# A change to a kernel

A Trainium2 kernel in Tile. Each change is traced through the code before it is run; then its result is given, and at the end why.

## The inputs

From the reference program:

~~~python
D_MODEL = 1024
BATCH = 1
SEQ = 512
DEPTH = 1
DEC_BATCH = 1
DEC_SEQ = 2048
PAST_LEN = 128
D_MIX = D_MODEL
D_A = D_MIX // 2
N_HEADS_A = 4
HEAD_A = D_A // N_HEADS_A
CHUNK_A = 128
D_B = D_MIX - D_A
N_HEADS_B = 4
HEAD_V_B = D_B // N_HEADS_B
D_K_B = D_B // 2
HEAD_K_B = D_K_B // N_HEADS_B
GATE_RANK = 16
GATE_NORMALIZER = 16.0
CHUNK_B = 64
EPS = 1e-6
SPLITS = [D_A, D_A, D_A, D_K_B, D_K_B, D_B, D_B, GATE_RANK, GATE_RANK]
D_IN = sum(SPLITS)
kernel_name = "hybrid_gmlp_gla_bidir_encoder"
_first_inputs = setup_inputs
_narrow_inputs = setup_inputs
_drawn_inputs = setup_inputs
def setup_inputs(seed: int = 0) -> dict:
    key = jax.random.key(seed)
    ks = jax.random.split(key, 16)
    f32 = jnp.float32
    nrm = lambda k, shape, scale: jax.random.normal(k, shape, f32) * scale
    return {
        "x_prompt": nrm(ks[0], (BATCH, SEQ, D_MODEL), 1.0),
        "x_sample": nrm(ks[1], (DEC_BATCH, DEC_SEQ, D_MODEL), 1.0),
        "norm_pre": 1.0 + nrm(ks[2], (DEPTH, D_MODEL), 0.02),
        "w_in": nrm(ks[3], (DEPTH, D_MODEL, D_IN), D_MODEL ** -0.5),
        "w_sp": nrm(ks[4], (DEPTH, N_HEADS_A, CHUNK_A, CHUNK_A), 0.5 * CHUNK_A ** -0.5),
        "b_sp": 1.0 + nrm(ks[5], (DEPTH, N_HEADS_A, CHUNK_A), 0.02),
        "g_v_a": 1.0 + nrm(ks[6], (DEPTH, D_A), 0.02),
        "w_gk_fwd": nrm(ks[7], (DEPTH, GATE_RANK, D_K_B), GATE_RANK ** -0.5),
        "b_gk_fwd": nrm(ks[8], (DEPTH, D_K_B), 0.01),
        "w_gk_bwd": nrm(ks[9], (DEPTH, GATE_RANK, D_K_B), GATE_RANK ** -0.5),
        "b_gk_bwd": nrm(ks[10], (DEPTH, D_K_B), 0.01),
        "g_norm_b": 1.0 + nrm(ks[11], (DEPTH, HEAD_V_B), 0.02),
        "w_out": nrm(ks[12], (DEPTH, D_MIX, D_MODEL), D_MIX ** -0.5),
        "norm_post": 1.0 + nrm(ks[13], (DEPTH, D_MODEL), 0.02),
    }
def setup_inputs(seed=0):
    import zlib
    import numpy as np
    out = dict(_first_inputs(seed))
    spreads = {}
    factors = {'b_sp': 33.92,
     'g_v_a': 63.549,
     'b_gk_fwd': 29.659,
     'b_gk_bwd': 27.66,
     'g_norm_b': 19.428,
     'norm_post': 11.011}
    for name, (base, spread) in spreads.items():
        noise = np.random.default_rng([zlib.crc32(name.encode()), seed]).standard_normal(out[name].shape)
        drawn = base * np.exp(spread * noise) if base else spread * noise
        out[name] = __import__('jax').numpy.asarray(drawn.astype(out[name].dtype))
    for name, factor in factors.items():
        out[name] = (out[name] * factor).astype(out[name].dtype)
    return out
def setup_inputs(seed=0):
    out = dict(_narrow_inputs(seed))
    wider = {'b_sp': 5.27, 'g_v_a': 5.45, 'g_norm_b': 5.3, 'norm_post': 3.1}
    for name, times in wider.items():
        mean = out[name].mean()
        out[name] = (mean + times * (out[name] - mean)).astype(out[name].dtype)
    return out
def setup_inputs(seed=0):
    import zlib
    import numpy as np
    out = dict(_drawn_inputs(seed))
    spreads = {}
    factors = {}
    for name, (base, spread) in spreads.items():
        noise = np.random.default_rng([zlib.crc32(name.encode()), seed]).standard_normal(out[name].shape)
        drawn = base * np.exp(spread * noise) if base else spread * noise
        out[name] = __import__('jax').numpy.asarray(drawn.astype(out[name].dtype))
    for name, factor in factors.items():
        out[name] = (out[name] * factor).astype(out[name].dtype)
    return out
~~~

## The kernel

This version passes the check below. Parts that the changes do not touch are left out, as marked.

~~~python
from contextlib import ExitStack
import concourse.bass as bass
import concourse.tile as tile
from concourse import bass_isa, mybir
from concourse._compat import with_exitstack
from concourse.masks import make_identity
F32 = mybir.dt.float32
F32R = mybir.dt.float32r
F16 = mybir.dt.float16
I32 = mybir.dt.int32
AF = mybir.ActivationFunctionType
ALU = mybir.AluOpType
AX = mybir.AxisListType
P = 128
D = 1024
KC = 8
BT = 512
NB = 5
H = 4
DK = 64
EPS = 1e-6
GN = 16.0
COL_U, COL_V, COL_Z, COL_Q, COL_VB, COL_ZB, COL_LR = 0, 512, 1024, 1536, 2048, 2560, 3072
XS = 1024.0
# ... lines 25 to 30 stand in the diff
                         w_out, norm_post, y_prompt, y_sample):
    nc = tc.nc
    PSUM = bass.MemoryType.PSUM
    cp = ctx.enter_context(tc.tile_pool(name="const", bufs=1))
    wp = ctx.enter_context(tc.tile_pool(name="wpool", bufs=7))
    hp = ctx.enter_context(tc.tile_pool(name="hpool", bufs=2))
    bp = ctx.enter_context(tc.tile_pool(name="big", bufs=3))
    xp = ctx.enter_context(tc.tile_pool(name="xpool", bufs=2))
    tp = ctx.enter_context(tc.tile_pool(name="temps", bufs=1))
    sp = ctx.enter_context(tc.tile_pool(name="small", bufs=3))
    dp = ctx.enter_context(tc.tile_pool(name="scratch", bufs=1, space=bass.MemoryType.DRAM))
    pj = ctx.enter_context(tc.tile_pool(name="ps_proj", bufs=2, space=PSUM))
    pt = ctx.enter_context(tc.tile_pool(name="ps_tr", bufs=2, space=PSUM))
    psx = ctx.enter_context(tc.tile_pool(name="ps_sc", bufs=1, space=PSUM))
    po = ctx.enter_context(tc.tile_pool(name="ps_out", bufs=2, space=PSUM))
    def xrows(t, n):
        if t < 512:
            return x_prompt[0, t:t + n, :]
        return x_sample[0, t - 512:t - 512 + n, :]
    def yrows(t, n):
        if t < 512:
            return y_prompt[0, t:t + n, :]
        return y_sample[0, t - 512:t - 512 + n, :]
    scr = [dp.tile([P, 4, 5, BT], F32, name=f"scr{b}", tag=f"scr{b}") for b in range(NB)]
    ident = cp.tile([P, P], F32, name="ident")
    make_identity(nc, ident)
    neghalf = cp.tile([P, 4], F32, name="neghalf")
# ... lines 58 to 72 stand in the diff
    ones1 = cp.tile([1, P], F32, name="ones1")
    nc.vector.memset(ones1, 1.0)
    early, mains, aux, late = [], [], [], []
    def step(tasks, rev=False):
        for g in list(reversed(tasks) if rev else tasks):
            if next(g, "end") == "end":
                tasks.remove(g)
    def slot(main=None, new=(), first=(), mrev=False, tiny=(), pre=(), bg=()):
        early.extend(first)
        aux.extend(new)
        for name in tiny:
# ... lines 84 to 88 left out
        step(aux)
        for name, n in bg:
            prep(name, n)
        if main is not None:
            mains.append(main)
            next(main)
        flush()
    hT = [None] * NB
    def x_square(xt, junk, name):
        ms = sp.tile([P, 1], F32, name=f"xms{name}", tag="xms", bufs=4)
        nc.scalar.activation(junk, xt, AF.Square, accum_out=ms)
        return ms
    def x_scale(ms):
        nc.vector.tensor_scalar(ms, ms, 1.0 / (D * XS * XS), EPS / (XS * XS), op0=ALU.mult, op1=ALU.add)
        nc.gpsimd.tensor_tensor(ms, ms, neghalf[:, 0:1], op=ALU.pow)
        return ms
    def x_split(b, i, xs, xt, ms):
        nc.scalar.activation(xs[:, 0, :], xt, AF.Copy, scale=ms)
        nc.vector.scalar_tensor_tensor(xs[:, 1, :], xt, ms, xs[:, 0, :], op0=ALU.mult, op1=ALU.subtract)
# ... lines 108 to 110 left out
    def g_xprep(b, i, brief=False):
        xt = xp.tile([P, D], F32, name=f"x{b}_{i}", tag="x")
        nc.sync.dma_start(out=xt, in_=xrows(b * BT + i * P, P))
        yield
        xs = xp.tile([P, 2, D], F16, name=f"xs{b}_{i}", tag="x")
        ms = x_scale(x_square(xt, xs[:, 0, :], f"{b}_{i}"))
        if not brief:
            yield
        x_split(b, i, xs, xt, ms)
        yield
        if i == 0:
            hT[b] = hp.tile([P, KC, 2, BT], F16, name=f"hT{b}", tag="hT")
        x_transpose(b, i, xs)
    def x0_diag(i, ms):
        d = tp.tile([P, P], F32, name=f"xdia{i}", tag="S")
        nc.gpsimd.tensor_scalar(d, ident, ms, None, op0=ALU.mult)
        return d
    def x0_transpose(i, xt, d=None):
        trs = []
        for j in range(2):
            pool, tag = (pt, "tr") if i % 2 == 0 else (pj, "pj")
            tr = pool.tile([P, 4, P], F32, name=f"xtr{i}_{j}", tag=tag)
            for k in range(4):
                xk = xt[:, (4 * j + k) * P:(4 * j + k + 1) * P]
                if d is None:
                    nc.tensor.transpose(tr[:, k, :], xk, ident)
                else:
                    nc.tensor.matmul(tr[:, k, :], lhsT=xk, rhs=d, start=True, stop=True)
            trs.append(tr)
        return trs
    def x0_hi(i, trs):
        for j in range(2):
            nc.scalar.activation(hT[0][:, 4 * j:4 * j + 4, 0, i * P:(i + 1) * P], trs[j], AF.Copy)
    def x0_lo(i, trs, j):
        nc.vector.tensor_tensor(hT[0][:, 4 * j:4 * j + 4, 1, i * P:(i + 1) * P], trs[j],
                                hT[0][:, 4 * j:4 * j + 4, 0, i * P:(i + 1) * P], op=ALU.subtract)
    def row_bound(mx, name, by, m1=None):
        nc.vector.scalar_tensor_tensor(mx, mx, TINY, by, op0=ALU.max, op1=ALU.mult)
        if m1 is None:
            m1 = sp.tile([P, 1], F32, name=f"m1_{name}", tag="s_m1", bufs=2)
        nc.vector.tensor_reduce(m1, mx, axis=AX.X, op=ALU.max)
        return m1
    def g_pow2(m1, name, bank):
        n = m1.shape[1]
        def turn():
            for j in range(n):
                nc.tensor.transpose(bank[0:1, j * P:(j + 1) * P], m1[:, j:j + 1], ident)
        late.append(turn)
        yield "hold"
        m2 = sp.tile([1, n], F32, name=f"m2_{name}", tag="s_m21", bufs=2)
        nc.vector.tensor_reduce(m2, bank[0:1, 0:n * P].rearrange("o (n p) -> o n p", p=P), axis=AX.X, op=ALU.max)
        late.append(lambda: nc.tensor.matmul(bank[:, 256:256 + n], lhsT=ones1, rhs=m2, start=True, stop=True))
        yield "hold"
        e = sp.tile([P, n], F32, name=f"e_{name}", tag="s_e", bufs=3)
        nc.vector.tensor_scalar(e.bitcast(I32), bank[:, 256:256 + n].bitcast(I32), 0x7F800000, None,
                                op0=ALU.bitwise_and)
        yield e
    def flush():
# ... lines 169 to 180 stand in the diff
    def split_k(hi, lo, r, s):
        nc.scalar.activation(hi, r, AF.Copy, scale=s)
        nc.vector.scalar_tensor_tensor(lo, r, s, hi, op0=ALU.mult, op1=ALU.subtract)
    raws, rawt, W, EV, EVH = {}, {}, {}, {}, {}
    def wload(col, name, halves=(0, 1)):
        if 0 in halves:
            pool, tag = (hp, "hT") if name == "qk" else (wp, "W")
            r = pool.tile([P, KC, 512], F32, name=f"raw_{name}", tag=tag)
            raws[name] = [r[:, k, :] for k in range(KC)]
            rawt[name] = r
        for j in halves:
            nc.sync.dma_start(out=rawt[name][:, 4 * j:4 * j + 4, :], in_=w_rows[:, 4 * j:4 * j + 4, col:col + 512])
    def g_wprep(name):
        r = rawt[name]
        w = wp.tile([P, KC, 2, 512], F16, name=f"w_{name}", tag="W")
        W[name] = w
        if name == "zb":
            mx = sp.tile([P, 5], F32, name=f"mx_{name}", tag="s_mx5", bufs=2)
            nc.scalar.activation(w[:, 0:4, 0, :], r[:, 0:4, :], AF.Abs, accum_out=mx[:, 0:1])
            nc.vector.tensor_reduce(mx[:, 1:5], r[:, 4:8, :], axis=AX.X, op=ALU.max, apply_absolute_value=True)
            m1 = row_bound(mx, name, anp5)
            yield
        else:
            m1 = sp.tile([P, 1], F32, name=f"m1_{name}", tag="s_m1w", bufs=2)
            nc.scalar.activation(w[:, :, 0, :], r, AF.Abs, accum_out=m1)
            yield
            nc.vector.tensor_scalar(m1, m1, TINY, anp1, op0=ALU.max, op1=ALU.mult)
        pool, tag = (pt, "tr") if name in ("zb", "vb") else (psx, "X")
        p2 = g_pow2(m1, name, pool.tile([P, 512], F32, name=f"bank_{name}", tag=tag))
# ... lines 210 to 216 stand in the diff
            yield
    preps = {}
    def prep(name, n):
        if name not in preps:
            preps[name] = g_consts_sp() if name == "sp" else g_wprep(name)
        for _ in range(n):
            next(preps[name], None)
    def load_lr():
        raws["lr"] = tp.tile([P, KC, 32], F32, name="raw_lr", tag="ga")
        nc.sync.dma_start(out=raws["lr"], in_=w_rows[:, :, COL_LR:COL_LR + 32])
    def bound_lr(m1):
        mx = sp.tile([P, KC], F32, name="mx_lr", tag="s_mx", bufs=2)
        nc.vector.tensor_reduce(mx, raws["lr"], axis=AX.X, op=ALU.max, apply_absolute_value=True)
        row_bound(mx, "lr", anp, m1)
    def wprep_lr(e):
        r = raws["lr"]
        nps, EV["lr"] = scales(e, "lr")
        w = cp.tile([P, KC, 64], F16, name="w_lr")
        W["lr"] = w
        nc.vector.tensor_tensor(r, r, nps.rearrange("p (k o) -> p k o", o=1).to_broadcast([P, KC, 32]), op=ALU.mult)
        nc.scalar.activation(w[:, :, 0:32], r, AF.Copy)
        nc.vector.tensor_tensor(w[:, :, 32:64], r, w[:, :, 0:32], op=ALU.subtract)
    C = {}
    def wgs_zero():
        C["wgs"] = tp.tile([P, H, 2, DK], F32, name="wgs", tag="ot")
        nc.gpsimd.memset(C["wgs"], 0.0)
    def load_wgk():
        for d, wgk in enumerate((w_gk_fwd, w_gk_bwd)):
            for j in range(3):
                r0 = 64 * d + 16 * j
                nc.sync.dma_start(out=C["wgs"][r0:r0 + 16, :, d, :], in_=wgk[0].rearrange("r (h d) -> r h d", d=DK))
    def load_consts():
        C["wsp_raw"] = tp.tile([P, H, P], F32, name="wsp_raw", tag="pr")
        nc.sync.dma_start(out=C["wsp_raw"], in_=w_sp[0].rearrange("h i j -> i h j"))
        bgk = C["bgk"] = cp.tile([P, H], F32, name="bgk")
        nc.sync.dma_start(out=bgk[0:64], in_=b_gk_fwd[0].rearrange("(h p) -> p h", p=DK))
        nc.sync.dma_start(out=bgk[64:128], in_=b_gk_bwd[0].rearrange("(h p) -> p h", p=DK))
        bsp = C["bsp"] = cp.tile([P, H, P], F32, name="bsp")
        nc.sync.dma_start(out=bsp, in_=b_sp[0].partition_broadcast(P))
        gv = C["gv"] = cp.tile([P, H], F32, name="gv")
        nc.sync.dma_start(out=gv, in_=g_v_a[0].rearrange("(h p) -> p h", p=P))
        gnorm = C["gnorm"] = cp.tile([P, 1], F32, name="gnorm")
        nc.sync.dma_start(out=gnorm, in_=g_norm_b[0].rearrange("(p o) -> p o", o=1))
    def gate_consts():
        jlec = cp.tile([P, P], F32, name="jlec")
# ... lines 262 to 264 left out
        C["jmask"] = jlec.bitcast(I32).rearrange("p (o c) -> p o c", o=1).to_broadcast([P, H, P])
        C["smask"] = smask = cp.tile([P, 2 * BT], F16, name="smask")
        nc.gpsimd.memset(smask, 1.0)
        nc.gpsimd.memset(smask.rearrange("p (c t) -> p c t", t=P)[:, :, 0:1], 0.0)
        lomask = sp.tile([P, 1], F32, name="lomask", tag="s_m1", bufs=2)
        nc.vector.tensor_reduce(lomask, ident.rearrange("p (d r) -> p d r", r=64)[:, :, 16:32], axis=AX.XY, op=ALU.add)
        wgs = C["wgs"].rearrange("p h g d -> p (h g d)")
        whi = tp.tile([P, 512], F32, name="wg_hi", tag="ob")
        nc.scalar.activation(whi.bitcast(F32R), wgs, AF.Copy)
        nc.vector.tensor_tensor(wgs, wgs, whi, op=ALU.subtract)
        nc.vector.copy_predicated(whi, lomask.bitcast(I32).to_broadcast([P, 512]), wgs)
        wg = C["wg"] = cp.tile([P, H, 2, DK], F32R, name="wg")
# ... lines 277 to 280 left out
    def g_consts_sp():
        m_sp = sp.tile([P, 1], F32, name="m_sp", tag="s_m1", bufs=2)
        nc.vector.tensor_reduce(m_sp, C["wsp_raw"], axis=AX.XY, op=ALU.max, apply_absolute_value=True)
        nc.vector.tensor_scalar(m_sp, m_sp, TINY * TINY, None, op0=ALU.max)
        yield
        p2 = g_pow2(m_sp, "sp", psx.tile([P, 512], F32, name="bank_sp", tag="Y"))
        yield next(p2)
        yield next(p2)
        e_sp = next(p2)
        s_sp = sp.tile([P, 1], F32, name="s_sp", tag="s_inv", bufs=2)
        nc.vector.reciprocal(s_sp, e_sp)
        nc.vector.tensor_scalar(s_sp, s_sp, WS, None, op0=ALU.mult)
        nc.vector.tensor_scalar(C["gv"], C["gv"], e_sp, 1.0 / (WS * VS), op0=ALU.mult, op1=ALU.mult)
        wtr = pt.tile([P, H, P], F32, name="wtr", tag="tr")
        def mm():
            for h in range(H):
                nc.tensor.transpose(wtr[:, h, :], C["wsp_raw"][:, h, :], ident)
        late.append(mm)
        yield
        wspT = C["wspT"] = cp.tile([P, H, 2, P], F16, name="wspT")
# ... lines 301 to 306 stand in the diff
        n = 0
        for k in range(KC):
            for a, c in ((0, 0), (0, 1), (1, 0)):
                nc.tensor.matmul(ps, lhsT=hT[b][:, k, a, i * P:(i + 1) * P], rhs=w[:, k, c, :],
                                 start=(n == 0), stop=(n == 3 * KC - 1))
                n += 1
        return ps
    def proj_ch(b, w, col, name):
        ps = pj.tile([P, 512], F32, name=name, tag="pj")
        n = 0
        for k in range(KC):
            for a, c in ((0, 0), (1, 0), (0, 1)):
                nc.tensor.matmul(ps, lhsT=w[:, k, c, col:col + P], rhs=hT[b][:, k, a, :],
                                 start=(n == 0), stop=(n == 3 * KC - 1))
                n += 1
        return ps
    va = [None] * NB
    vb = [None] * NB
    QE = [None] * NB
    KE = [None] * NB
    lrs = [None] * NB
    ev_v = [None, None]
    def v_gelu(b, i, ps, tag):
        v = tp.tile([P, 512], F32, name=f"vf{b}_{i}", tag=tag)
        for j in range(2):
            hs = slice(256 * j, 256 * (j + 1))
            nc.scalar.activation(v[:, hs], ps[:, hs], AF.Gelu_apprx_tanh, scale=ev_v[j])
        return v
    def v_stats(b, i, v):
        st = sp.tile([P, 6], F32, name=f"vst{b}_{i}", tag="vst")
        nc.vector.bn_stats(st, v)
        mv = sp.tile([P, 2], F32, name=f"vmv{b}_{i}", tag="vmv", bufs=4)
        nc.vector.bn_aggr(mv, st)
        rs = sp.tile([P, 1], F32, name=f"vrs{b}_{i}", tag="vrs", bufs=4)
        nc.vector.tensor_scalar(rs, mv[:, 1:2], 1.0 / (VS * VS), EPS / (VS * VS), op0=ALU.mult, op1=ALU.add)
        nc.gpsimd.tensor_tensor(rs, rs, neghalf[:, 0:1], op=ALU.pow)
        return v, mv, rs
    def v_split(b, i, v, mv, rs):
        if i == 0:
            va[b] = tp.tile([P, 4, 2, 512], F16, name=f"va{b}", tag="va")
        nc.vector.tensor_scalar(v, v, mv[:, 0:1], rs, op0=ALU.subtract, op1=ALU.mult)
        hi, lo = va[b][:, i, 0, :], va[b][:, i, 1, :]
        nc.scalar.activation(hi, v, AF.Copy)
        nc.gpsimd.tensor_tensor(lo, v, hi, op=ALU.subtract)
    def g_v(b, i):
        ps = proj_tok(b, i, W["v"], f"pv{b}_{i}")
        yield
        v = v_stats(b, i, v_gelu(b, i, ps, ("gu", "th")[i % 2]))
# ... lines 355 to 357 left out
    def g_u(b, h):
        pu = proj_ch(b, W["u"], h * P, f"pu{b}_{h}")
        yield
        gus[b, h] = tp.tile([P, BT], F32, name=f"gu{b}_{h}", tag=("gu", "gm", "ga", "gs")[h] if b == 0 else "gu")
        nc.scalar.activation(gus[b, h], pu, AF.Gelu_apprx_tanh, scale=EV["u"])
    def g_z(b, h):
        pz = proj_ch(b, W["z"], h * P, f"pz{b}_{h}")
        yield
        th = tp.tile([P, 4, P], F32, name=f"th{b}_{h}", tag="th")
        t = th.rearrange("p c t -> p (c t)")
        nc.scalar.activation(t, pz, AF.Tanh, scale=EVH["z"])
        nc.vector.scalar_tensor_tensor(t, t, 1.0, pz, op0=ALU.add, op1=ALU.mult)
        nc.gpsimd.tensor_tensor(t, t, gus[b, h], op=ALU.mult)
        sv = pt.tile([P, 4, P], F32, name=f"sv{b}_{h}", tag="tr")
        def mm():
            for i in range(4):
                for n, (a, c) in enumerate(((0, 0), (0, 1), (1, 0))):
                    nc.tensor.matmul(sv[:, i, :], lhsT=va[b][:, i, a, h * P:(h + 1) * P], rhs=C["wspT"][:, h, c, :],
                                     start=(n == 0), stop=(n == 2))
        late.append(mm)
        yield
        t3 = tp.tile([P, 4, P], F32, name=f"t3{b}_{h}", tag="t3")
# ... lines 380 to 385 stand in the diff
    def g_zb(b, i):
        ps = proj_tok(b, i, W["zb"], f"pzb{b}_{i}")
        yield
        th = tp.tile([P, BT], F32, name=f"tb{b}_{i}", tag=TB_TAGS[b][i % len(TB_TAGS[b])])
        nc.scalar.activation(th, ps, AF.Tanh, scale=EVH["zb"])
        nc.vector.scalar_tensor_tensor(th, th, 1.0, ps, op0=ALU.add, op1=ALU.mult)
        yield
        nc.sync.dma_start(out=scr[b][:, i, 2, :], in_=th)
    def g_vb(b, i):
        ps = proj_tok(b, i, W["vb"], f"pvb{b}_{i}")
# ... lines 396 to 398 left out
        nc.scalar.activation(vb[b][:, i, :], ps, AF.Copy, scale=EV["vb"])
    def g_qk(b, c):
        ps = proj_ch(b, W["qk"], c * P, f"pqk{b}_{c}")
        yield
        dst = QE[b] if c < 2 else KE[b]
        s = EVH["qk"] if c < 2 else EV["qk"]
        for hh in range(2):
            h = 2 * (c % 2) + hh
            for d in range(2):
                o = dst[64 * d:64 * d + 64, h, :]
                nc.vector.scalar_tensor_tensor(o, ps[64 * hh:64 * hh + 64, :], s[64 * d:64 * d + 64], o,
                                               op0=ALU.mult, op1=ALU.mult)
# ... lines 411 to 415 left out
    def g_lr(b):
        plr = pt.tile([P, 4, 64], F32, name=f"plr{b}", tag="tr")
        def mm():
            for i in range(4):
                for k in range(KC):
                    for a in range(2):
                        n = 64 if a == 0 else 32
                        nc.tensor.matmul(plr[:, i, 0:n], lhsT=hT[b][:, k, a, i * P:(i + 1) * P],
                                         rhs=W["lr"][:, k, 0:n], start=(k == 0 and a == 0),
                                         stop=(k == KC - 1 and a == 1))
        late.append(mm)
        yield
        t = tp.tile([P, 4, 2, 2, 16], F32, name=f"lrt{b}", tag="gm")
        nc.scalar.activation(t.rearrange("p i a d r -> p i (a d r)"), plr, AF.Copy, scale=EV["lr"])
        l = tp.tile([P, 4, 2, 16], F32, name=f"lrl{b}", tag="ga")
        nc.vector.tensor_tensor(l, t[:, :, 0], t[:, :, 1], op=ALU.add)
        sk = tp.tile([P, 4, 2, 4, 16], F32, name=f"lrk{b}", tag="gs")
# ... lines 433 to 435 left out
        nc.vector.tensor_tensor(sk[:, :, :, 2, :].bitcast(F32R), l, sk[:, :, :, 0, :], op=ALU.subtract)
        if b > 0:
            o = tp.tile([P, 4, P], F32R, name=f"lr{b}", tag="lrs")
            tr = tp.tile([P, 4, P], F32, name=f"lrtr{b}", tag="ot")
            for c in range(4):
                for q in range(4):
                    nc.vector.transpose(out=tr[32 * c:32 * c + 32, :, 32 * q:32 * q + 32],
                                        in_=sk[32 * q:32 * q + 32].rearrange("p i d g r -> p i (d g r)")
                                        [:, :, 32 * c:32 * c + 32])
            nc.scalar.activation(o[0:64], tr[0:64], AF.Copy)
            nc.vector.tensor_copy(o[64:128, :, ::-1], tr[64:128])
            lrs[b] = o
            return
        tr = pt.tile([P, 4, P], F32, name=f"lrtr{b}", tag="tr")
        def tr_mm():
            for i in range(4):
                nc.tensor.transpose(tr[:, i, :], sk[:, i].rearrange("p d g r -> p (d g r)"), ident)
# ... lines 453 to 462 left out
            ps = pt.tile([P, 512], F32, name=f"pg{b}_{h}", tag="tr")
# ... lines 464 to 480 left out
        nc.scalar.activation(A, A, AF.Exp, scale=-1.0)
# ... lines 482 to 501 left out
        nc.scalar.activation(A, M, AF.Exp, scale=-1.0 / GN)
        nc.scalar.activation(M, M, AF.Exp, scale=1.0 / GN)
        abb = ab[:, :, 4 * b:4 * b + 4, :]
        nc.scalar.activation(abb, abb, AF.Exp, scale=-1.0 / GN)
# ... lines 506 to 518 left out
    def g_gla(b, i):
        g = 4 * b + i
        first = g in (0, 4)
        f, r = slice(0, 64), slice(64, 128)
        tk = slice(i * P, (i + 1) * P)
        X = psx.tile([P, H, P], F32, name=f"X{g}", tag="X")
        Y = psx.tile([P, H, P], F32, name=f"Y{g}", tag="Y")
        kt = tp.tile([P, H, P], F32, name=f"kt{g}", tag="kt")
        on_pe = g in PE_TR
        tr = pt.tile([P, H, P], F32, name=f"ktr{g}", tag="tr") if on_pe else None
        def k_transpose(q):
            d = slice(32 * q, 32 * q + 32)
# ... lines 531 to 533 left out
        def mm():
            for h in range(H):
                nc.tensor.matmul(X[:, h, :], lhsT=KE[b][f, h, tk], rhs=QE[b][f, h, tk], start=True, stop=True)
                nc.tensor.matmul(Y[:, h, :], lhsT=KE[b][r, h, tk], rhs=QE[b][r, h, tk], start=True, stop=True)
            if on_pe:
                for h in range(H):
                    nc.tensor.transpose(tr[:, h, :], KE[b][:, h, tk], ident)
        late.append(mm)
# ... lines 542 to 545 left out
        pr = tp.tile([P, H, P], F32, name=f"pr{g}", tag="pr")
        nc.scalar.activation(pr, Y, AF.Copy)
        nc.vector.copy_predicated(pr, C["jmask"], X)
        if on_pe:
            nc.scalar.activation(kt, tr, AF.Copy)
# ... lines 551 to 554 left out
        S = tp.tile([P, H, P], F32, name=f"S{g}", tag="S")
        if first:
            nc.gpsimd.memset(S[f], 0.0)
        else:
            nc.gpsimd.tensor_tensor(S[f], U[f], decay_row(f, g), op=ALU.mult)
# ... lines 560 to 568 left out
        late.append(kv_mm)
        yield
        if first:
            nc.vector.tensor_copy(U[f], kv[f])
        else:
            nc.vector.tensor_tensor(U[f], kv[f], S[f], op=ALU.add)
        nc.scalar.activation(S[r], kv[r], AF.Copy)
        ob = tp.tile([P, H, P], F32, name=f"ob{g}", tag="ob")
        nc.scalar.activation(ob, o, AF.Copy)
        yield
        nc.sync.dma_start(out=scr[b][:, i, 3, :], in_=S)
        nc.sync.dma_start(out=scr[b][:, i, 0, :], in_=ob)
# ... lines 581 to 607 stand in the diff
        g = order[t]
        b, i = g // 4, g % 4
        if t % 3 == 1:
            L = wp.tile([P, 5, 512], F32, name=f"L{g}", tag="W")
        else:
            L = hp.tile([P, 5, 512], F32, name=f"L{g}", tag="hT")
        nc.sync.dma_start(out=L, in_=scr[b][:, i])
        yield
        r = slice(64, 128)
        kvb = L[r, 3, :].rearrange("p (h e) -> p h e", e=P)
        if g in (3, 4 * NB - 1):
            nc.vector.tensor_copy(U[r], kvb)
            nc.vector.memset(kvb, 0.0)
        else:
            tmp = tp.tile([P, H, P], F32, name=f"ub{g}", tag="ga")
            nc.vector.tensor_tensor(tmp[r], U[r], decay_row(r, g), op=ALU.mult)
            if g not in (0, 4):
                nc.vector.tensor_tensor(U[r], tmp[r], kvb, op=ALU.add)
            nc.scalar.activation(kvb, tmp[r], AF.Copy)
        yield
        ps = po.tile([P, H, P], F32, name=f"oi{g}", tag="ok")
        def mm():
            for h in range(H):
                nc.tensor.matmul(ps[:, h, :], lhsT=L[:, 1, h * P:(h + 1) * P], rhs=L[:, 3, h * P:(h + 1) * P],
                                 start=True, stop=True)
        late.append(mm)
        yield
        o = L[:, 0, :].rearrange("p (h e) -> p h e", e=P)
        nc.vector.tensor_tensor(o, o, ps, op=ALU.add)
        sq = tp.tile([P, H, P], F32, name=f"sq{g}", tag="gm")
        ms = sp.tile([P, H], F32, name=f"oms{g}", tag="oms")
        for h in range(H):
# ... lines 640 to 662 stand in the diff
            if t not in outs:
                outs[t] = g_out(t)
            next(outs[t], None)
        return
        yield
# ... lines 668 to 674 stand in the diff
        pss = [ps, psx.tile([P, 512], F32, name="py_end", tag="X") if parts > 1 else None]
# ... lines 676 to 684 stand in the diff
            if t == 0:
                R3["xres"] = tp.tile([P, 2, D], F32, name="xres", tag="va")
            nc.sync.dma_start(out=R3["xres"][:, t % 2, :], in_=xrows(g * P, P))
        yield
        if n == 0:
            ys[g] = (xp.tile([P, D], F32, name=f"y{g}", tag="x"), sp.tile([P, 3], F32, name=f"yms{g}", tag="yms"))
        y, ms = ys[g]
        junk = tp.tile([P, 512], F16, name=f"junk{g}_{n}", tag="gu")
        end = parts > 1
        r = sp.tile([P, 1], F32, name=f"yr{g}", tag="yr") if n else None
        def square(j, cs):
            nc.scalar.activation(junk[:, cs], pss[j][:, cs], AF.Square, accum_out=ms[:, n + j:n + j + 1])
        def weight(j, cs):
            nc.vector.tensor_tensor(y[:, n * 512:(n + 1) * 512][:, cs], pss[j][:, cs], npost[n][:, cs], op=ALU.mult)
# ... lines 699 to 714 stand in the diff
        if not end:
            yield
        c0 = 0
        for w in (384, 384, 256) if end else (512, 512):
            cs = slice(c0, c0 + w)
            c0 += w
            nc.vector.scalar_tensor_tensor(y[:, cs], y[:, cs], r, R3["xres"][:, t % 2, cs], op0=ALU.mult, op1=ALU.add)
            if end:
                nc.sync.dma_start(out=yrows(g * P, P)[:, cs], in_=y[:, cs])
        if not end:
# ... lines 725 to 727 left out
    hT[0] = hp.tile([P, KC, 2, BT], F16, name="hT0", tag="hT")
    W["v"] = wp.tile([P, KC, 2, 512], F16, name="w_v", tag="W")
    x01 = []
    rawv = []
    def load_v(j):
        r = bp.tile([P, KC, 256], F32, name=f"raw_v{j}", tag="big8")
        for k in (0, 4):
            nc.sync.dma_start(out=r[:, k:k + 4, :], in_=w_rows[:, k:k + 4, COL_V + 256 * j:COL_V + 256 * (j + 1)])
        rawv.append(r)
    def load_x(i):
        xt = xp.tile([P, D], F32, name=f"x0_{i}", tag="x")
        nc.sync.dma_start(out=xt, in_=xrows(i * P, P))
        x01.append(xt)
    warm = pj.tile([P, P], F32, name="warm", tag="pj")
    def busy(n):
        for _ in range(n):
            nc.tensor.transpose(warm, ident, ident)
# ... lines 745 to 748 left out
    x23 = bp.tile([P, 2, D], F32, name="x23", tag="big8")
# ... lines 750 to 755 left out
    wload(COL_ZB, "zb")
# ... lines 757 to 761 left out
    def sq0(i):
        return x_square(xs0[i].rearrange("p (k c) -> p k c", c=P), hT[0][:, :, 0, i * P:(i + 1) * P], f"0_{i}")
    def maxv(j, k, n, out):
        nc.vector.tensor_reduce(out, rawv[j][:, k:k + n, :], axis=AX.X, op=ALU.max, apply_absolute_value=True)
    def sumv(j, k, n, out):
        nc.scalar.activation(W["v"][:, k:k + n, 0, 256 * j:256 * (j + 1)], rawv[j][:, k:k + n, :], AF.Abs,
                             accum_out=out)
    pv = [po.tile([P, 512], F32, name="pv0_0", tag="ok"), po.tile([P, 512], F32, name="pv0_1", tag="ok"),
          psx.tile([P, 512], F32, name="pv0_2", tag="X"), psx.tile([P, 512], F32, name="pv0_3", tag="Y")]
    def v0_mm(i, j, *ks):
        cs = slice(256 * j, 256 * (j + 1))
        for k in ks or range(KC):
            for n, (a, c) in enumerate(((0, 0), (0, 1), (1, 0))):
                nc.tensor.matmul(pv[i][:, cs], lhsT=hT[0][:, k, a, i * P:(i + 1) * P], rhs=W["v"][:, k, c, cs],
                                 start=(k == 0 and n == 0), stop=(k == KC - 1 and n == 2))
    def v0_split(j, k, nps):
        cs = slice(256 * j, 256 * (j + 1))
        split_k(W["v"][:, k, 0, cs], W["v"][:, k, 1, cs], rawv[j][:, k, :], nps[:, k:k + 1])
    def x0_scaled(i, ms):
# ... lines 781 to 787 left out
    p2 = g_pow2(row_bound(mx, "v0", anp4), "v0", pv[3])
# ... lines 789 to 811 left out
    m1 = sp.tile([P, 2], F32, name="m1_v1", tag="s_m12", bufs=1)
# ... lines 813 to 815 left out
    mx = sp.tile([P, 5], F32, name="mx_v1", tag="s_mx5", bufs=2)
# ... lines 817 to 820 left out
    t3 = x0_transpose(3, xs0[3])
# ... lines 822 to 825 left out
    row_bound(mx, "v1", anp5, m1[:, 0:1])
    x0_hi(3, t3)
    x0_lo(3, t3, 0)
    x0_lo(3, t3, 1)
    v0_mm(2, 0)
    p2 = g_pow2(m1, "v1", pt.tile([P, 512], F32, name="bank_v1", tag="tr"))
    next(p2)
    flush()
    next(p2)
# ... lines 835 to 837 left out
    e = next(p2)
    nps, ev_v[1] = scales(e[:, 0:1], "v1")
    for k in range(KC):
        v0_split(1, k, nps)
    prep("zb", 1)
# ... lines 843 to 845 left out
    prep("zb", 1)
    flush()
    prep("zb", 1)
# ... lines 849 to 852 left out
    prep("zb", 9)
    v00 = v_gelu(0, 0, pv[0], "gu")
    v0_mm(3, 1)
    vst = [v_stats(0, 0, v00), v_stats(0, 1, v_gelu(0, 1, pv[1], "th"))]
    def g_v0_stats():
        for i in (2, 3):
            vst.append(v_stats(0, i, v_gelu(0, i, pv[i], ("S", "ob")[i - 2])))
# ... lines 860 to 866 left out
    aux.extend([g_v0_split(i) for i in range(4)])
    early.append(g_lr(b))
    slot()
    units = ([g_zb(b, i) for i in range(4)] + [g_vb(b, i) for i in range(4)] + [g_u(b, h) for h in range(H)]
             + [g_qk(b, c) for c in (0, 2, 1, 3)] + [g_z(b, h) for h in range(H)])
    extra = {2: [g_gate_consts()], 8: [g_xprep(1, 0)], 11: [g_xprep(1, 1)], 14: [g_xprep(1, 2)],
             16: [g_gla(b, 0), g_xprep(1, 3)], 18: [g_gla(b, 1)]}
    first = {0: [g_v0_stats()], 4: [g_gates(b)]}
    tiny = {0: ["vb"], 1: ["vb"], 2: ["u"], 3: ["u"], 4: ["qk"], 5: ["qk", "sp"], 6: ["sp"], 9: ["z"], 10: ["z"]}
    pre = {2: [("vb", 4)], 3: [("vb", 5)], 11: [("z", 3)], 12: [("z", 3)], 13: [("z", 3)]}
    plan = {1: [("u", 1)], 3: [("qk", 1)], 4: [("u", 4), ("sp", 1)], 5: [("u", 5)], 6: [("qk", 4)], 7: [("qk", 5)],
            8: [("sp", 1), ("z", 1)], 9: [("sp", 2)]}
    for s, u in enumerate(units):
        slot(u, new=extra.get(s, ()), first=first.get(s, ()), tiny=tiny.get(s, ()), pre=pre.get(s, ()),
# ... lines 881 to 886 stand in the diff
        extra = {}
        gates = {0: [g_lr(b)], 4: [g_gates(b)]}
        if b == 1:
            gates = {3: [g_lr(b)], 6: [g_gates(b)]}
        def at(s, *gens):
            extra.setdefault(s, []).extend(gens)
        chunks = [(b, i, 16 + 2 * i) for i in range(4)]
        if b == 1:
# ... lines 895 to 913 stand in the diff
           3: [S(3), S(2), S(5)], 4: [S(4), S(3), S(4)], 5: [S(4), S(3), S(5), S(6)]}
    for s in range(2 * NT):
        t, n = s // 2, s % 2
        if s in new:
            seq = new[s]
        elif n == 0:
            seq = [S(t + 1), S(t + 2)]
        else:
            seq = [S(t + 2), S(t + 1), S(t + 3), S(t + 4)]
# ... lines 923 to 928 stand in the diff
_INS = ["x_prompt", "x_sample", "norm_pre", "w_in", "w_sp", "b_sp", "g_v_a", "w_gk_fwd", "b_gk_fwd",
        "w_gk_bwd", "b_gk_bwd", "g_norm_b", "w_out", "norm_post"]
_OUTS = [((1, 512, 1024), "float32"), ((1, 2048, 1024), "float32")]
def kernel(**inputs):
    import numpy as _np
    import concourse.bacc as _bacc
    import concourse.tile as _tile
    from concourse import mybir as _mybir
    from concourse.bass_utils import run_bass_kernel_spmd as _run
    nc = _bacc.Bacc("TRN2", target_bir_lowering=False, num_devices=1,
                    dynamic_dma_scratch_size=256)
    arrays, args = {}, []
    for name in _INS:
        a = _np.ascontiguousarray(inputs[name])
        arrays[f"in_{name}_dram"] = a
        args.append(nc.dram_tensor(f"in_{name}_dram", a.shape, _mybir.dt.from_np(a.dtype), kind="ExternalInput").ap())
    for i, (shape, dtype) in enumerate(_OUTS):
        dt = _mybir.dt.from_np(_np.dtype(dtype))
        args.append(nc.dram_tensor(f"out_{i}_dram", shape, dt, kind="ExternalOutput").ap())
# ... lines 948 to 952 left out
~~~

## The check

Each version is built for the chip and then run in the instruction-level simulator with its race detector on. The run must end, and the outputs must be finite and agree with the reference within bounds. A version can fail by a data race, a semaphore race, a deadlock, NaN or inf, wrong values, a read of memory that it has not written, or a refusal by the build. The simulator fills memory that was never written with NaN and refuses most reads of bytes that still belong to an earlier tile. Tile gives a tile its slot at its first write; tiles of one tag take their slots in the order in which the code first writes them, while other ready work may be reordered; a deadlock over slots is found when the kernel is built.

## Change 1, to the kernel above

~~~diff
--- before.py
+++ after.py
@@ -25,6 +25,8 @@
 WS = 16384.0
 VS = 512.0
 TINY = 1e-15
+AS = 2.0 ** -10
+OS = 2.0 ** 14
 @with_exitstack
 def tile_hybrid_gmlp_gla(ctx: ExitStack, tc: tile.TileContext, x_prompt, x_sample, norm_pre, w_in,
                          w_sp, b_sp, g_v_a, w_gk_fwd, b_gk_fwd, w_gk_bwd, b_gk_bwd, g_norm_b,
@@ -58,15 +60,13 @@
     nc.vector.memset(neghalf, -0.5)
     npre = cp.tile([P, KC], F32, name="npre")
     nc.sync.dma_start(out=npre, in_=norm_pre[0].rearrange("(k p) -> p k", p=P))
-    anp = cp.tile([P, KC], F32, name="anp")
+    anps = cp.tile([P, KC + 10], F32, name="anps")
+    anp, anp5, anp1, anp4 = anps[:, 0:8], anps[:, 8:13], anps[:, 13:14], anps[:, 14:18]
     nc.scalar.activation(anp, npre, AF.Abs)
     nc.vector.tensor_scalar(anp, anp, TINY, None, op0=ALU.max)
-    anp5 = cp.tile([P, 5], F32, name="anp5")
     nc.vector.tensor_reduce(anp5[:, 0:1], anp[:, 0:4], axis=AX.X, op=ALU.max)
     nc.vector.tensor_copy(anp5[:, 1:5], anp[:, 4:8])
-    anp1 = cp.tile([P, 1], F32, name="anp1")
     nc.vector.tensor_reduce(anp1, anp, axis=AX.X, op=ALU.max)
-    anp4 = cp.tile([P, 4], F32, name="anp4")
     nc.vector.tensor_reduce(anp4[:, 0:1], anp[:, 0:4], axis=AX.X, op=ALU.max)
     nc.vector.tensor_reduce(anp4[:, 3:4], anp[:, 6:8], axis=AX.X, op=ALU.max)
     nc.vector.tensor_copy(anp4[:, 1:3], anp[:, 4:6])
@@ -169,12 +169,14 @@
         for f in late:
             f()
         late.clear()
+    evs = {}
     def scales(e, name):
         inv = sp.tile([P, 1], F32, name=f"inv_{name}", tag="s_inv", bufs=2)
         nc.vector.reciprocal(inv, e)
         nps = sp.tile([P, KC], F32, name=f"nps_{name}", tag="s_nps", bufs=3)
         nc.vector.tensor_scalar(nps, npre, inv, WS, op0=ALU.mult, op1=ALU.mult)
-        ev = cp.tile([P, 1], F32, name=f"ev_{name}")
+        evs[name] = cp.tile([P, 2], F32, name=f"ev_{name}")
+        ev = evs[name][:, 0:1]
         nc.vector.tensor_scalar(ev, e, 1.0 / (XS * WS), None, op0=ALU.mult)
         return nps, ev
     w_rows = w_in[0].rearrange("(k p) c -> p k c", p=P)
@@ -210,7 +212,7 @@
         yield next(p2)
         yield next(p2)
         nps, EV[name] = scales(next(p2), name)
-        EVH[name] = cp.tile([P, 1], F32, name=f"evh_{name}")
+        EVH[name] = evs[name][:, 1:2]
         nc.gpsimd.tensor_scalar(EVH[name], EV[name], DK ** -0.5 if name == "qk" else 0.5, None, op0=ALU.mult)
         for k in range(KC):
             split_k(w[:, k, 0, :], w[:, k, 1, :], raws[name][k], nps[:, k:k + 1])
@@ -301,6 +303,11 @@
         split_k(wspT[:, :, 0, :], wspT[:, :, 1, :], wtr, s_sp)
     ab = cp.tile([P, 2, 4 * NB, H], F32, name="ab")
     wst = cp.tile([P, 4 * NB, H], F32, name="wst")
+    cols = cp.tile([P, 48], F32, name="cols")
+    sqA = cols[:, 0:20].rearrange("p (b h) -> p b h", h=H)
+    sO, mO, epsO = (cols[:, 20 + NB * j:20 + NB * (j + 1)] for j in range(3))
+    sumO = cols[:, 35:43].rearrange("p (a n) -> p a n", a=2)
+    wsO, wqO, rhoO, bbO = cols[:, 43:45], cols[:, 45:46], cols[:, 46:47], cols[:, 47:48]
     U = cp.tile([P, H, P], F32, name="U")
     def proj_tok(b, i, w, name):
         ps = pj.tile([P, 512], F32, name=name, tag="pj")
@@ -380,6 +387,7 @@
         nc.vector.scalar_tensor_tensor(t3, sv, C["gv"][:, h:h + 1],
                                        C["bsp"][:, h:h + 1, :].to_broadcast([P, 4, P]), op0=ALU.mult, op1=ALU.add)
         nc.vector.scalar_tensor_tensor(t3, th, EVH["z"], t3, op0=ALU.mult, op1=ALU.mult)
+        nc.scalar.activation(th, t3, AF.Square, scale=AS, accum_out=sqA[:, b, h:h + 1])
         yield
         nc.sync.dma_start(out=scr[b][:, :, 4, h * P:(h + 1) * P], in_=t3)
     TB_TAGS = [("t3", "kt", "ot")] + [("t3", "kt")] * (NB - 1)
@@ -581,27 +589,66 @@
     wo = {}
     npost = []
     R3 = {}
-    def g_wout(n, half, j):
-        r = xp.tile([P, 2, 512], F32, name=f"wor{n}_{half}_{j}", tag="x")
+    def wout_piece(n, half, j, name):
+        r = xp.tile([P, 2, 512], F32, name=f"{name}{n}_{half}_{j}", tag="x")
         k0 = 4 * half + 2 * j
         nc.sync.dma_start(out=r, in_=w_out[0].rearrange("(k p) c -> p k c", p=P)[:, k0:k0 + 2, n * 512:(n + 1) * 512])
-        yield
-        if j == 0:
-            wo[n, half] = wp.tile([P, 4, 2, 512], F32R, name=f"wo{n}_{half}", tag="W")
-        w = wo[n, half]
-        hi, lo = w[:, 2 * j:2 * j + 2, 0, :], w[:, 2 * j:2 * j + 2, 1, :]
-        if half == 0:
-            nc.scalar.activation(hi, r, AF.Copy)
-            nc.vector.tensor_tensor(lo, r, hi.bitcast(F32), op=ALU.subtract)
-        else:
-            nc.scalar.activation(hi, r, AF.Copy, scale=C["gnorm"])
-            nc.vector.scalar_tensor_tensor(lo, r, C["gnorm"], hi.bitcast(F32), op0=ALU.mult, op1=ALU.subtract)
+        return r
+    def g_wout_bound(n, half, j):
+        r = wout_piece(n, half, j, "wob")
+        yield
+        nc.scalar.activation(r, r, AF.Abs, scale=C["gnorm"] if half else 1.0,
+                             accum_out=sumO[:, half, 2 * n + j:2 * n + j + 1])
+    def g_wout_scale():
+        m1 = sp.tile([P, 2], F32, name="m1_wo", tag="s_m12", bufs=1)
+        nc.vector.tensor_reduce(m1, sumO, axis=AX.X, op=ALU.add)
+        nc.vector.tensor_scalar(m1, m1, 1e-5, None, op0=ALU.max)
+        p2 = g_pow2(m1, "wo", pt.tile([P, 512], F32, name="bank_wo", tag="tr"))
+        yield next(p2)
+        yield next(p2)
+        e = next(p2)
+        inv = m1
+        nc.vector.reciprocal(inv, e)
+        nc.vector.tensor_scalar(wsO, inv, OS, None, op0=ALU.mult)
+        nc.vector.tensor_scalar(wqO, wsO[:, 0:1], (EPS * D) ** 0.5, None, op0=ALU.mult)
+        nc.vector.tensor_scalar(wsO[:, 1:2], wsO[:, 1:2], C["gnorm"], None, op0=ALU.mult)
+        nc.vector.tensor_scalar(rhoO, e[:, 1:2], inv[:, 0:1], EVH["zb"], op0=ALU.mult, op1=ALU.mult)
+        nc.vector.tensor_scalar(bbO, rhoO, P ** 0.5 * 1.01 * 2.0 ** 36 * AS, None, op0=ALU.mult)
+        nc.vector.tensor_tensor(bbO, bbO, bbO, op=ALU.mult)
+        onesq = R3["ones"] = tp.tile([P, P], F32, name="onesq", tag="ot")
+        nc.gpsimd.memset(onesq, 1.0)
+    def g_out_scale(b0, b1):
+        n = b1 - b0
+        bank = pt.tile([P, 512], F32, name=f"bank_o{b0}", tag="tr")
+        late.append(lambda: nc.tensor.matmul(bank[:, 0:n * H], lhsT=R3["ones"],
+                                             rhs=sqA[:, b0:b1].rearrange("p b h -> p (b h)"), start=True, stop=True))
+        yield
+        bs = slice(b0, b1)
+        s = sO[:, bs]
+        nc.vector.tensor_reduce(s, bank[:, 0:n * H].rearrange("p (b h) -> p b h", h=H), axis=AX.X, op=ALU.add)
+        nc.vector.tensor_scalar(s, s, bbO, (1e-5 * AS) ** 2, op0=ALU.add, op1=ALU.max)
+        nc.gpsimd.tensor_tensor(s, s, neghalf[:, 0:n], op=ALU.pow)
+        yield
+        nc.vector.tensor_scalar(s, s, AS * OS, None, op0=ALU.mult)
+        nc.vector.tensor_scalar(s.bitcast(I32), s.bitcast(I32), 0x7F800000, None, op0=ALU.bitwise_and)
+        nc.vector.tensor_scalar(mO[:, bs], s, rhoO, None, op0=ALU.mult)
+        nc.vector.tensor_scalar(epsO[:, bs], s, wqO, None, op0=ALU.mult)
+        nc.vector.tensor_tensor(epsO[:, bs], epsO[:, bs], epsO[:, bs], op=ALU.mult)
+    def g_wout(n, half, j):
+        r = wout_piece(n, half, j, "wor")
+        yield
+        if n not in wo:
+            wo[n] = wp.tile([P, KC, 2, 512], F16, name=f"wo{n}", tag="W")
+        k0 = 4 * half + 2 * j
+        split_k(wo[n][:, k0:k0 + 2, 0, :], wo[n][:, k0:k0 + 2, 1, :], r, wsO[:, half:half + 1])
     def g_npost():
         for n in range(2):
             t = tp.tile([P, 512], F32, name=f"npost{n}", tag=("lrs", "gs")[n])
             nc.sync.dma_start(out=t, in_=norm_post[0, n * 512:(n + 1) * 512].partition_broadcast(P))
             npost.append(t)
         yield
+        for t in npost:
+            nc.gpsimd.tensor_scalar(t, t, D ** 0.5, None, op0=ALU.mult)
     order = [3, 2, 1, 0] + list(range(4 * NB - 1, 3, -1))
     NT = len(order)
     def g_out(t):
@@ -640,23 +687,22 @@
             nc.scalar.activation(sq[:, h, :], o[:, h, :], AF.Square, accum_out=ms[:, h:h + 1])
         nc.gpsimd.tensor_scalar(ms, ms, 1.0 / P, EPS, op0=ALU.mult, op1=ALU.add)
         nc.gpsimd.tensor_tensor(ms, ms, neghalf, op=ALU.pow)
-        nc.gpsimd.tensor_scalar(ms, ms, EVH["zb"], None, op0=ALU.mult)
-        yield
-        OT = R3["OT"][:, t % 2]
+        nc.gpsimd.tensor_scalar(ms, ms, mO[:, b:b + 1], None, op0=ALU.mult)
+        yield
+        OT = R3["OT"][:, t % 4]
         oa = L[:, 4, :].rearrange("p (k t) -> p k t", t=P)
         for h in range(H):
             nc.vector.scalar_tensor_tensor(o[:, h, :], o[:, h, :], ms[:, h:h + 1], L[:, 2, h * P:(h + 1) * P],
                                            op0=ALU.mult, op1=ALU.mult)
-        nc.scalar.activation(OT[:, 0:4, 0, :], oa, AF.Copy)
-        nc.gpsimd.tensor_tensor(OT[:, 0:4, 1, :], oa, OT[:, 0:4, 0, :].bitcast(F32), op=ALU.subtract)
-        ot = pt.tile([P, H, P], F32, name=f"otr{g}", tag="tr")
-        def tr_mm():
-            for h in range(H):
-                nc.tensor.transpose(ot[:, h, :], o[:, h, :], ident)
-        late.append(tr_mm)
-        yield
-        nc.scalar.activation(OT[:, 4:8, 0, :], ot, AF.Copy)
-        nc.vector.tensor_tensor(OT[:, 4:8, 1, :], ot, OT[:, 4:8, 0, :].bitcast(F32), op=ALU.subtract)
+        ob = L[:, 1, :].bitcast(F16).rearrange("p (a c) -> p a c", a=2)
+        nc.scalar.activation(OT[:, 0:4, 0, :], oa, AF.Copy, scale=sO[:, b:b + 1])
+        nc.scalar.activation(ob[:, 0, :], L[:, 0, :], AF.Copy)
+        nc.gpsimd.tensor_tensor(ob[:, 1, :], L[:, 0, :], ob[:, 0, :], op=ALU.subtract)
+        nc.vector.scalar_tensor_tensor(OT[:, 0:4, 1, :], oa, sO[:, b:b + 1], OT[:, 0:4, 0, :],
+                                       op0=ALU.mult, op1=ALU.subtract)
+        yield
+        for a in range(2):
+            nc.sync.dma_start_transpose(out=OT[:, 4:8, a, :], in_=ob[:, a, :])
     outs = {}
     def out_step(t):
         if t < NT:
@@ -668,7 +714,7 @@
     ys = {}
     def g_main(t, n):
         g = order[t]
-        OT = R3["OT"][:, t % 2]
+        OT = R3["OT"][:, t % 4]
         ps = pj.tile([P, 512], F32, name=f"py{g}_{n}", tag="pj")
         parts = 2 if (t, n) == (NT - 1, 1) else 1
         cols = [slice(j * 512 // parts, (j + 1) * 512 // parts) for j in range(parts)]
@@ -676,9 +722,8 @@
         for cs, bank in zip(cols, pss):
             m = 0
             for k in range(KC):
-                w = wo[n, k // 4]
                 for a, c in ((0, 0), (0, 1), (1, 0)):
-                    nc.tensor.matmul(bank[:, cs], lhsT=OT[:, k, a, :], rhs=w[:, k % 4, c, cs],
+                    nc.tensor.matmul(bank[:, cs], lhsT=OT[:, k, a, :], rhs=wo[n][:, k, c, cs],
                                      start=(m == 0), stop=(m == 3 * KC - 1))
                     m += 1
         if n == 0:
@@ -699,16 +744,16 @@
         if end:
             square(0, cols[0])
             weight(0, cols[0])
-            nc.vector.tensor_scalar(ms[:, 0:1], ms[:, 0:1], ms[:, 1:2], EPS * D, op0=ALU.add, op1=ALU.add)
+            nc.vector.tensor_scalar(ms[:, 0:1], ms[:, 0:1], ms[:, 1:2], epsO[:, g // 4:g // 4 + 1],
+                                    op0=ALU.add, op1=ALU.add)
             square(1, cols[1])
-            nc.vector.tensor_scalar(r, ms[:, 2:3], ms[:, 0:1], 1.0 / D, op0=ALU.add, op1=ALU.mult)
+            nc.vector.tensor_tensor(r, ms[:, 2:3], ms[:, 0:1], op=ALU.add)
         else:
             weight(0, cols[0])
             square(0, cols[0])
             if n == 0:
                 return
-            nc.vector.tensor_tensor(r, ms[:, 0:1], ms[:, 1:2], op=ALU.add)
-            nc.vector.tensor_scalar(r, r, 1.0 / D, EPS, op0=ALU.mult, op1=ALU.add)
+            nc.vector.tensor_scalar(r, ms[:, 0:1], ms[:, 1:2], epsO[:, g // 4:g // 4 + 1], op0=ALU.add, op1=ALU.add)
         nc.gpsimd.tensor_tensor(r, r, neghalf[:, 0:1], op=ALU.pow)
         if end:
             weight(1, cols[1])
@@ -881,6 +926,7 @@
              bg=plan.get(s, ()))
         if s == 3:
             wload(COL_Z, "z")
+    wo_pieces = [(n, half, j) for n in range(2) for half in range(2) for j in range(2)]
     for b in range(1, NB):
         units = ([g_v(b, i) for i in range(4)] + [g_zb(b, i) for i in range(4)] + [g_vb(b, i) for i in range(4)]
                  + [g_qk(b, c) for c in (0, 2, 1, 3)] + [f(b, h) for h in range(H) for f in (g_u, g_z)])
@@ -895,19 +941,24 @@
             chunks += [(0, 2, 0), (0, 3, 2)]
         for bb, i, s in chunks:
             at(s, g_gla(bb, i))
+        if b in (2, 3):
+            for s, piece in zip((19, 20, 21, 22), wo_pieces[4 * (b - 2):]):
+                at(s, g_wout_bound(*piece))
+        if b == NB - 1:
+            at(2, g_wout_scale())
         if b < NB - 1:
             for i, s in enumerate((1, 6, 11, 15)):
                 at(s, g_xprep(b + 1, i))
         else:
-            for s, (n, half, j) in ((4, (0, 0, 0)), (5, (0, 0, 1)), (8, (0, 1, 0)), (9, (0, 1, 1)),
-                                    (22, (1, 0, 0)), (22, (1, 0, 1)), (23, (1, 1, 0)), (23, (1, 1, 1))):
-                at(s, g_wout(n, half, j))
+            for s, piece in zip((5, 6, 12, 13, 14, 15, 16, 17), wo_pieces):
+                at(s, g_wout(*piece))
+            at(7, g_out_scale(0, NB - 1))
             at(14, g_npost())
             for s, t in ((17, 0), (19, 0), (19, 1), (20, 0), (21, 0), (21, 1), (22, 0), (22, 1), (23, 0), (23, 1)):
                 at(s, out_step(t))
         for s, u in enumerate(units):
             if b == NB - 1 and s == 17:
-                R3["OT"] = wp.tile([P, 2, KC, 2, P], F32R, name="OT", tag="W")
+                R3["OT"] = wp.tile([P, 4, KC, 2, P], F16, name="OT", tag="W")
             slot(u, new=extra.get(s, ()), first=gates.get(s, ()))
     S = out_step
     new = {0: [S(1), S(2), S(3)], 1: [S(1), S(2), S(3)], 2: [S(2), S(2), S(3), S(4)],
@@ -923,6 +974,8 @@
         if s == 1:
             next(S(2), None)
             next(aux[0])
+        if s == 2:
+            aux.append(g_out_scale(NB - 1, NB))
         slot(g_main(t, n), new=seq, mrev=s > 2)
     for _ in range(4):
         slot()
~~~

### Trace

1. Hunks in order.
 - New constants AS and OS.
 - `anps` [P,18] replaces four const tiles.
 - `evs[name]` [P,2] holds ev and evh.
 - `cols` [P,48] is cut into sqA, sO, mO, epsO, sumO, wsO, wqO, rhoO and bbO.
 - `g_z` gains a Square into `th` with `accum_out=sqA`.
 - The w_out load is split into bound, scale and fp16 split passes (tags "x", "s_m12", "tr", "ot", "W").
 - `g_out_scale` is new; `g_npost` scales its tiles.
 - `g_out` writes OT with `t % 4`, in F16, and two DMA transposes replace the PE transposes.
 - `g_main` uses `wo[n]` and epsO.
 - The schedules in blocks 2, 3 and 4 and at tail slot 2 are changed.

2. Const pieces. `anp`=0:8, `anp5`=8:13, `anp1`=13, `anp4`=14:18: disjoint, total 18. Each is written by the same lines as before, ahead of use. `cols`: 20 for sqA, 20:35 for three groups of 5, 35:43 sumO (2x4), 43:45, 45, 46, 47; total 48, no overlap. EVH is column 1 of the tile whose column 0 is EV, and the gpsimd line writes it before any use.

3. Space. If small tiles round to 32 bytes, four anp tiles (128 B) become one of 96 B, five evh tiles (160 B) vanish, and cols adds 192 B: net zero. The full total cannot be formed from the printed lines. All other new tiles reuse tags at equal or smaller size: a wob piece is 2·512·4 = 4096 B, as x; wo[n] is 8·2·512·2 = 16384 B; OT is 4·8·2·128·2 = 16384 B.

4. Is sqA complete before its reads? `g_out_scale(0, 4)` starts at block 4 slot 7. The last unit of block 3, `g_z(3,3)`, starts at slot 23 and reaches its Square two steps later. For block 4, `g_z(4,3)` starts at slot 23 and squares at tail slot 1; `aux.append(g_out_scale(NB - 1, NB))` comes at s == 2. All columns precede the matmul in program order, and Tile adds the semaphore.

5. Is mO/sO[:, 4] written before it is read? g_out_scale steps at tail slots 2, 3 and 4, so mO[:,4] is written at slot 4. The first chunk of block 4 is t=4 (g=19). S(4) runs once at slot 2, twice at 4 and once at 5: its fourth stage, which reads `mO[:, b:b + 1]`, falls at slot 5. That is one slot after the write. For t=0 the fourth stage is at block 4 slot 21, against writes at slot 9.

6. Do the transposes finish before g_main reads OT? g_out keeps six stages. t=0: slots 17,19,20,21,22,23, then main at tail 0. t=1: 19,21,22,23, tail 0, tail 1; main at 2. t=2: tail 0, the extra `next(S(2), None)` and slot 1, twice at 2, once at 3; main at 4. t=3: slots 0 to 5; main at 6. t=4: slot 2, two at 4, then 5, 6, 7; main at 8. A middle t: one step in pair t-4, one in t-3, two in t-2, two in t-1. Each write precedes its matmuls.

7. L now lives until stage six because `in_=ob[:, a, :]` lies in it. Can the "hT" slots deadlock? L(5) needs L(2)'s slot: at slot 3 the list is S(3), S(2), S(5), and S(2) takes stage six before S(5) loads. L(6) needs L(3): slot 5 lists S(3) before S(6). In general S(t+1) stands before S(t+4) in the odd list. The cycle does not form.

8. "W" order: wo[0] is first written at block 4 slot 6, wo[1] at slot 15, L(1) at slot 19, OT at slot 22. Six weights hold slots when block 4 begins, leaving one; v frees after the g_v units, then zb, vb and qk. Fewer tiles are needed than the four old wo tiles.

9. "x" order: the last `g_xprep` of a block starts at slot 15 and ends by 18; wob pieces run at 19 to 22, each released a slot later; the next xprep is at slot 1. In block 4 pieces at 5, 6, 12 to 17 meet no xprep, and y comes at the tail. Two slots suffice.

10. "ot": `lrtr4` is read at block 4 slot 1; onesq is written at slot 4 and lives to tail slot 2. No printed later writer uses "ot"; part of g_gates is left out. "tr": bank_wo is written from the slot 2 flush and read last at slot 4, bank_o0 lasts from flush 7 to slot 8, and both are read in aux ahead of the next flush.

11. Does bitcast storage clash? `L[:, 1, :]` was the lhsT of the oi matmul, emitted at stage three; ob is written at stage five, after stage four read that matmul's result. 512 F32 give 1024 F16, viewed as 2x512. The Trainium skill's DMA page asks for a 2-byte dtype, an SBUF destination, HWDGE and a partition dimension that is a multiple of 16: F16, OT, nc.sync and 128 meet it. It also warns about two transposing streams; the printed ones sit on the sync queue, and Tile serializes streams anyway. OT offsets are multiples of 256 B, so aligned.

12. Algebra. PSUM carries sO·OS/e0 times the true sum: half 0 has sO·oa with w·OS/e0; half 1 has ob·sO·e1/e0·EVH with w·gnorm·OS/e1, and rhoO is e1·inv0·EVH. wqO is taken from wsO[:,0], and gnorm enters only wsO[:,1], so epsO = EPS·D·k². r is (Σ+epsO)^-0.5 and npost carries √D. In the end case ms0 gets ms1 and eps, then ms2 is added: three partial sums, once each.

13. Does fp16 overflow or lose bits? oa·sO cannot exceed OS = 16384, as s is an inverse root of the block's whole sum plus bbO. bbO bounds ob by √128·2^36·rho, also under 16384. With gnorm up to about 25, e1/e0 is about 32 and EVH about 2^-20, so sO is near 2^-11. Values around 0.005 to 0.01 remain, and the fp16 low part resolves 6e-8, near 1e-5 relative: small.

14. Operand rules: GpSimd touches only SBUF (`ob`, s, npost); two pointer scalars are both F32; the F16 matmuls have both operands F16; neghalf [P,4] covers n=4 and n=1.

15. Forecast: no certain fault. The riskiest access is the read of mO[:, 4] at tail slot 5, closed by `aux.append(g_out_scale(NB - 1, NB))` at s == 2, three steps earlier. Remaining doubt is the space margin, hidden "ot" users and the size-changing bitcast.

Verdict before the run: it passes the check (chance of passing: 77 in 100).

### Result

The version passed the check. It also gave the right result on a Trainium2 chip.

## Why change 1 passed

A near version read memory that it had not written, or went out of bounds:

~~~text
RuntimeError: Attempt to read data for sbuf tensor cols_117 (id: 13) accessed memory that's partially uninitialized
~~~

From that version to this one:

~~~diff
--- before.py
+++ after.py
@@ -975,5 +975,5 @@
             next(S(2), None)
             next(aux[0])
-        if s == 0:
+        if s == 2:
             aux.append(g_out_scale(NB - 1, NB))
         slot(g_main(t, n), new=seq, mrev=s > 2)
~~~

The weakest place is the last block's scale. `g_out_scale(NB - 1, NB)` queues a matmul whose rhs is `sqA[:, b0:b1]`, the four block-4 columns. The column for h = 3 comes from `g_z(4, 3)`, the last of 24 units (index 23). It projects at slot 23, runs Tanh and queues the `sv` matmuls at tail slot 0, and executes `accum_out=sqA[:, b, h:h + 1]` at tail slot 1.

With `if s == 2:` the matmul is emitted in slot 2's flush, after all four writes, so Tile sees a read after a write.

The near version's `if s == 0:` emits it in slot 0's flush, one slot before the Square. Tile orders accesses as traced, so a later write cannot serve that read. The message says `cols` was "partially uninitialized". It does not name the pair; the h = 3 column of block 4 is the likely one.

The other side holds too. `mO`, `sO` and `epsO` for block 4 are written at slots 3 and 4. S(4), the first block-4 chunk, runs at slots 2, 4, 4, 5, so its fourth stage reads `mO` at slot 5. The rule, write before read in emission order, comes from the code and the message.

The trace in hindsight. The forecast was right. Step 4 decided it: Square at tail slot 1, matmul at slot 2. Step 5 closed the late side, and its slots recount correctly.

Step 15 named the `mO` read as riskiest, with three slots between append and read. The near version broke at the early side instead, which step 4 had already covered.

The order inside `slot`, used in steps 4 to 6, rests partly on left-out lines. Step 10 left part of `g_gates` unseen, and steps 3 and 13 used an assumed padding and estimated magnitudes. The pass settles, for this build and these inputs, the doubts over space, hidden "ot" users and the bitcast.

To carry over. When a statistic gathered by staged generators feeds a later scale, count slots both ways: the last accumulating write must be emitted before the collecting read, and the scale's write before its first consumer.
